# A change to a kernel

A Trainium2 kernel in Tile for eight cores. Each change is traced through the code before it is run; then its result is given, and at the end why.

## The inputs

From the reference program:

~~~python
D_MODEL = 1024
BATCH = 1
SEQ = 512
DEPTH = 2
RW_HEADS = 8
RW_HEAD_DIM = 64
RW_WIDTH = RW_HEADS * RW_HEAD_DIM
RW_DECAY_RANK = 64
RW_ICLR_RANK = 64
RW_GATE_RANK = 160
RW_GN_EPS = 64e-5
RW_PROJ = 3 * RW_WIDTH + RW_DECAY_RANK + RW_ICLR_RANK + RW_GATE_RANK
SC_WIDTH = 512
SC_CONV = 3
SC_PROJ = 3 * SC_WIDTH
AB_PROJ = RW_PROJ + SC_PROJ
AB_OUT_IN = RW_WIDTH + SC_WIDTH
DIL_PATTERNS = ((128, 1), (512, 4), (2048, 16))
N_GROUPS = 3
DIL_HEADS = 8
DIL_HEAD_DIM = 64
DIL_WIDTH = DIL_HEADS * DIL_HEAD_DIM
DIL_PROJ = N_GROUPS * 3 * DIL_WIDTH
BLOCK = 128
N_BUCKETS = 32
MAX_DISTANCE = 2048
D_FF = 4 * D_MODEL
N_EVEN = (DEPTH + 1) // 2
N_ODD = DEPTH // 2
DEEPNORM_ALPHA = (2 * DEPTH) ** 0.25
DEEPNORM_BETA = (8 * DEPTH) ** -0.25
LN_EPS = 1e-5
kernel_name = 'hybrid_rwkv7_shortconv_dilated_attn_trunk'
_drawn_inputs = setup_float32
def setup_float32(seed: int = 0) -> dict:
    key = jax.random.key(0)
    ks = iter(jax.random.split(key, 32))
    D = D_MODEL
    def nrm(shape, s):
        return s * jax.random.normal(next(ks), shape, jnp.float32)
    return {
        'x': nrm((BATCH, SEQ, D), 1.0),
        'c': nrm((BATCH, D), 1.0),
        'ada_w': nrm((DEPTH, D, 6 * D), 0.1 * D ** -0.5),
        'ada_b': nrm((DEPTH, 6 * D), 0.01),
        'ln_g': 1.0 + nrm((DEPTH, 2, D), 0.02),
        'ln_b': nrm((DEPTH, 2, D), 0.02),
        'ab_w_in': nrm((N_EVEN, D, AB_PROJ), D ** -0.5),
        'rw_mu': jax.random.uniform(next(ks), (N_EVEN, RW_PROJ), jnp.float32),
        'rw_w0': -2.0 + nrm((N_EVEN, RW_WIDTH), 1.0),
        'rw_w_up': nrm((N_EVEN, RW_DECAY_RANK, RW_WIDTH), RW_DECAY_RANK ** -0.5),
        'rw_a0': nrm((N_EVEN, RW_WIDTH), 0.5),
        'rw_a_up': nrm((N_EVEN, RW_ICLR_RANK, RW_WIDTH), RW_ICLR_RANK ** -0.5),
        'rw_g_up': nrm((N_EVEN, RW_GATE_RANK, RW_WIDTH), RW_GATE_RANK ** -0.5),
        'rw_k_k': 0.85 + nrm((N_EVEN, RW_WIDTH), 0.05),
        'rw_k_a': 1.0 + nrm((N_EVEN, RW_WIDTH), 0.05),
        'rw_r_k': nrm((N_EVEN, RW_HEADS, RW_HEAD_DIM), 0.1),
        'rw_lnx_g': 1.0 + nrm((N_EVEN, RW_WIDTH), 0.02),
        'rw_lnx_b': nrm((N_EVEN, RW_WIDTH), 0.02),
        'sc_conv_w': nrm((N_EVEN, SC_CONV, SC_WIDTH), SC_CONV ** -0.5),
        'ab_w_out': nrm((N_EVEN, AB_OUT_IN, D), DEEPNORM_BETA * AB_OUT_IN ** -0.5),
        'dil_w_qkv': nrm((N_ODD, D, DIL_PROJ), D ** -0.5),
        'dil_w_out': nrm((N_ODD, DIL_WIDTH, D), DEEPNORM_BETA * DIL_WIDTH ** -0.5),
        'rel_bias': nrm((N_BUCKETS, N_GROUPS * DIL_HEADS), 0.5),
        'mlp_w1': nrm((DEPTH, D, D_FF), D ** -0.5),
        'mlp_w2': nrm((DEPTH, D_FF, D), DEEPNORM_BETA * D_FF ** -0.5),
    }
def setup_float32(seed=0):
    import zlib
    import numpy as np
    out = dict(_drawn_inputs(seed))
    spreads = {}
    factors = {'ada_b': 4.023,
     'rw_w_up': 4.352,
     'rw_k_k': 123.112,
     'rw_k_a': 6.986,
     'rw_lnx_g': 77.726,
     'rw_lnx_b': 79.554}
    for name, (base, spread) in spreads.items():
        noise = np.random.default_rng([zlib.crc32(name.encode()), seed]).standard_normal(out[name].shape)
        drawn = base * np.exp(spread * noise) if base else spread * noise
        out[name] = jnp.asarray(drawn.astype(out[name].dtype))
    for name, factor in factors.items():
        out[name] = (out[name] * factor).astype(out[name].dtype)
    return out
def setup_inputs():
    return {k: jnp.asarray(v).astype(jnp.bfloat16) for k, v in setup_float32(0).items()}
~~~

## The kernel

This version passes the check below. Parts that the changes do not touch are left out, as marked.

~~~python
import math
from contextlib import ExitStack
import numpy as np
import ml_dtypes
import concourse.bass as bass
from concourse import mybir
from concourse.kernels.custom_comms.mesh import tile_mesh_allgather_device, tile_mesh_alltoall_device
F32 = mybir.dt.float32
BF = mybir.dt.bfloat16
U16 = mybir.dt.uint16
ALU = mybir.AluOpType
ACT = mybir.ActivationFunctionType
AX = mybir.AxisListType
GROUPS = [list(range(8))]
W8 = ("core_a", "core_b", "hbm")
ALPHA = 4.0 ** 0.25
LN_EPS = 1e-5
# ... lines 18 to 65 left out
def kernel(tc, ins, outs):
    nc = tc.nc
    PE, V, S, G, SY = nc.tensor, nc.vector, nc.scalar, nc.gpsimd, nc.sync
# ... lines 69 to 83 left out
    with ExitStack() as stack:
# ... lines 85 to 88 left out
        def T(shape, dt, name, tag=None, bufs=None):
            return pool[0].tile(shape, dt, name=name, tag=tag or name, bufs=bufs)
        def P(shape, dt, name):
            return sb.tile(shape, dt, name=name)
        def PS(name, dt=F32):
            return psp.tile([128, 512 if dt == F32 else 1024], dt, name=name, tag="ps")
        def mm(out, lhsT, rhs, start=True, stop=True):
            return PE.matmul(out, lhsT, rhs, start=start, stop=stop, skip_group_check=True)
# ... lines 97 to 109 left out
        SY.dma_start(out=ccol[:], in_=ins["c"][0].rearrange("(p a) -> p a", a=1))
        cb = P([128, 448], BF, "cb")
        S.dma_start(out=cb[:, 0:128], in_=c_bf[:, 0:128])
        ident, anti = cb[:, 0:128], cb[:, 128:256]
        bdones, bdC = cb[:, 256:384], cb[:, 384:448]
        ada1 = T([128, 2048], BF, "ada1")
        SY.dma_start(out=ada1[:], in_=ins["ada_w"][0, :, 0:2048])
        adab_r = T([96, 128], BF, "adab_r")
        SY.dma_start(out=adab_r[:], in_=ins["ada_b"][:, :].flatten().rearrange("(a p) -> a p", p=128))
# ... lines 119 to 121 left out
        S.dma_start(out=cb[:, 128:448], in_=c_bf[:, 128:448])
# ... lines 123 to 130 left out
        G.dma_start(out=vrow[3:5, :], in_=rmu[0, 1536:1792].rearrange("(a p) -> a p", p=128))
        G.dma_start(out=vrow[5:6, 0:32], in_=rmu[:, 1792:1824])
        for j, n in enumerate(("rw_w0", "rw_a0", "rw_k_k", "rw_k_a")):
            o_, i_ = dup(vrow[6 + j:7 + j, :], ins[n][:, :])
# ... lines 135 to 138 left out
        epsc = P([128, 4], F32, "epsc")
# ... lines 140 to 145 left out
        ones = P([128, 128], BF, "ones")
# ... lines 147 to 166 left out
        def behind(dma, inst):
            tc.add_manual_dep(
                dma.ins, inst.ins.name,
                mybir.DependencyInfo(mybir.DependencyClass.Sync, mybir.DependencyReason.DATA),
                reason="bulk loads follow the exchange",
            )
        w_lr = T([128, 8, 288], BF, "w_lr")
        wA = T([128, 8, 3, 128], BF, "wA")
        behind(SY.dma_start(out=w_lr[:, 0:4], in_=win[:, 0:4, 1536:1824]), gate1)
        SY.dma_start(out=w_lr[:, 4:8], in_=win[:, 4:8, 1536:1824])
        wup = T([128, 64], BF, "wup")
        SY.dma_start(out=wup[0:64, :], in_=ins["rw_w_up"][0])
        SY.dma_start(out=wup[64:128, :], in_=ins["rw_a_up"][0])
# ... lines 180 to 183 left out
        SY.dma_start(out=mk[:], in_=c_mk[:, :, :])
        vrow2 = T([8, 128], BF, "vrow2")
        G.memset(vrow2[:], 0.0)
        for j, src in enumerate((ins["rw_r_k"][0], ins["rw_lnx_g"][:, :], ins["rw_lnx_b"][:, :])):
            o_, i_ = dup(vrow2[j:j + 1, :], src)
            SY.dma_start(out=o_, in_=i_)
        SY.dma_start(out=vrow2[3:6, 64:128], in_=ins["sc_conv_w"][0])
        gup = T([128, 2, 64], BF, "gup")
        SY.dma_start(out=gup[:, 0, :], in_=ins["rw_g_up"][0, 0:128, :])
        SY.dma_start(out=gup[0:32, 1, :], in_=ins["rw_g_up"][0, 128:160, :])
        ada2 = T([128, 4096], BF, "ada2")
        SY.dma_start(out=ada2[:], in_=ins["ada_w"][0, :, 2048:6144])
        ada3 = T([128, 6144], BF, "ada3")
        SY.dma_start(out=ada3[:], in_=ins["ada_w"][1, :, :])
        lnr = P([64, 128], BF, "lnr")
        SY.dma_start(out=lnr[0:32, :], in_=ins["ln_g"][:, :, :].flatten().rearrange("(a p) -> a p", p=128))
        SY.dma_start(out=lnr[32:64, :], in_=ins["ln_b"][:, :, :].flatten().rearrange("(a p) -> a p", p=128))
        xo = T([64, 1024], BF, "xo")
        SY.dma_start(out=xo[:], in_=ins["x"][0, bass.ds(pid * 64, 64), :])
# ... lines 203 to 205 left out
        SY.dma_start(out=oh[:], in_=c_oh[:, :])
# ... lines 207 to 211 left out
        wout = P([128, 8, 1024], BF, "wout")
# ... lines 213 to 229 left out
        adab = P([128, 96], F32, "adab")
# ... lines 231 to 233 left out
        mod0 = P([128, 48], F32, "mod0")
        mod1 = P([128, 48], F32, "mod1")
# ... lines 236 to 283 left out
        def fill(n=None):
            for _ in range(len(fillers) if n is None else min(n, len(fillers))):
                fillers.pop(0)()
# ... lines 287 to 379 left out
        def prod(name, h, lhs, rhs, add=None, eng=None):
# ... lines 381 to 447 left out
        for h in R2:
            N8[h] = prod("N8", h, N4T[h], N4[h], eng=1)
# ... lines 450 to 453 left out
        for h in R2:
# ... lines 455 to 458 left out
            pks.append(pk[:].rearrange("p (c a t) -> p c a t", c=2, a=2))
        V.copy_predicated(AakT[0], mb(4), pks[0][:, :, 0, :])
        for h in R2:
            DT[h] = prod("DT", h, N8[h], D3T[h], D3T[h], eng=h)
# ... lines 463 to 465 left out
        ptk = [PS("p_tok", BF) for _ in R2]
        for h in R2:
            for c in range(2):
                cs = slice(c * 128, (c + 1) * 128)
                for j, src in enumerate((hp(AR, h)[:, c, 0, :], hp(Bt, h)[:, cs], hp(Kt, h)[:, cs])):
                    PE.transpose(ptk[h][:, (c * 3 + j) * 64:(c * 3 + j + 1) * 64], src, ident[HV[h][0]:HV[h][1], HV[h][0]:HV[h][1]])
        pvv = [ptk[h][:, 0:384].rearrange("p (c j d) -> p c j d", c=2, j=3) for h in R2]
        fill(2)
        for h in R2:
            Q[h] = prod("Q", h, DT[h], No[h])
            QT[h] = prod("QT", h, No[h], DT[h], eng=1)
        pvt = [PS("p_vt") for _ in R2]
# ... lines 478 to 480 left out
        for h in R2:
            S.copy(tok[h][:, :, 1:3, :], pvv[h][:, :, 1:3, :])
            V.tensor_copy(tok[h][:, :, 0, :], pvt[h][:, 0:128].rearrange("p (c d) -> p c d", c=2))
            V.tensor_copy(RHS[h][:, :, 0:64], pvv[h][:, :, 0, :])
        fill(1)
        for h in R2:
            Q2[h] = prod("Q2", h, QT[h], Q[h])
            Q2T[h] = prod("Q2T", h, Q[h], QT[h], eng=1)
# ... lines 489 to 492 left out
        fill()
        for h in R2:
            gateb = V.tensor_copy(RHS[h][:, :, 64:128], pav[:, h * 128:(h + 1) * 128].rearrange("p (c v) -> p c v", c=2))
        G.tensor_add(mgx[0:32, 1:512], mgx[0:32, 1:512], tgx[:, 0:511])
        for h in R2:
            X0[h] = prod("X0", h, DT[h], RHS[h], eng=h)
        p_m2 = PS("p_m2")
        parts = [(ada2, m, m) for m in range(32)] + [(ada3, m, 32 + m) for m in range(48)]
        for w_, m, o_ in parts:
            fillers.append(lambda w_=w_, m=m, o_=o_: mm(p_m2[:, o_:o_ + 1], w_[:, m * 128:(m + 1) * 128], cT[:]))
        mg0 = mixa(p_g0, 128, 4, "g0")
        tg0 = T([128, 512], BF, "shift_g0")
        S.activation(tg0[:], p_g0[:], ACT.Identity, scale=vec[:, 4:5])
        G.tensor_add(mg0[:, 1:512], mg0[:, 1:512], tg0[:, 0:511])
        fill(16)
        for h in R2:
# ... lines 509 to 514 stand in the diff
        sg0 = sigm(gs0[:], ge0[:], mg0[:], 128)
        sg1[0]()
        sg1[1]()
        pm = PS("p_m")
        ph = PS("p_h")
        py = PS("p_y")
        mm(ph[0:64, 0:256], zrow[:, 0:64], zrow[:, 0:256], True, False)
        mm(py[:, 0:256], zrow[:, 0:128], zrow[:, 0:256], True, False)
        for h in R2:
            X2[h] = prod("X2", h, Q2T[h], X1[h], X1[h], eng=h)
        for c in range(4):
            h, cc = divmod(c, 2)
            mm(ph[0:64, c * 64:(c + 1) * 64], tok[h][:, cc, 2, :], tok[h][:, cc, 0, :], False, False)
            mm(py[HV[h][0]:HV[h][1], cc * 128:(cc + 1) * 128], tok[h][:, cc, 0, :], ArkT[h][:, cc, :], False, False)
# ... lines 529 to 533 left out
        for h in R2:
            X3[h] = prod("X3", h, Q4T[h], X2[h], X2[h], eng=h)
# ... lines 536 to 538 left out
        hh_, b_, c_ = mrh[64:128, :], mkb[64:128, :], mvc[64:128, :]
        cvf = T([128, 4, 512], F32, "cvf")
        zc, t0, t1 = cvf[64:128, 0, :], cvf[64:128, 1, :], cvf[64:128, 2, :]
        with tc.high_priority(400):
            G.tensor_mul(zc, c_, hh_)
            G.tensor_scalar_mul(t0, zc, vec[64:128, 21:22])
            G.tensor_scalar_mul(t1[:, 1:512], zc[:, 0:511], vec[64:128, 20:21])
            G.tensor_add(t0[:, 1:512], t0[:, 1:512], t1[:, 1:512])
            G.tensor_scalar_mul(t1[:, 2:512], zc[:, 0:510], vec[64:128, 19:20])
            G.tensor_add(t0[:, 2:512], t0[:, 2:512], t1[:, 2:512])
            ycat = T([128, 8, 64], BF, "ycat")
            G.tensor_mul(ycat[64:128].rearrange("p s t -> p (s t)"), t0, b_)
        w1, w2 = [None, None], [None, None]
        def load_mlp(l, alloc, g_):
            w1[l] = alloc([128, 8, 512], BF, f"w1_{l}")
            d = SY.dma_start(out=w1[l][:], in_=ins["mlp_w1"][l].rearrange("(k p) n -> p k n", p=128))
            behind(d, g_)
            w2[l] = alloc([128, 4, 1024], BF, f"w2_{l}")
            d = SY.dma_start(out=w2[l][:], in_=ins["mlp_w2"][l].rearrange("(k p) n -> p k n", p=128))
            behind(d, g_)
        load_mlp(0, P, gateb)
# ... lines 560 to 562 left out
        pq = [PS("p_q") for _ in R2]
# ... lines 564 to 569 left out
        def trans(c):
            m_ = pm[0:64, c * 64:(c + 1) * 64]
            mm(m_, xw(c), tok[c // 2][:, c % 2, 1, :], True, False)
            mm(m_, ident[0:64, 0:64], ident[0:64, 0:64], False, True)
        def query(c):
            h, cc = divmod(c, 2)
            q_ = pq[h][0:64, cc * 128:(cc + 1) * 128]
            mm(q_, xw(c), ArbT[h][:, cc, :], True, False)
            mm(q_, ident[HV[h][0]:HV[h][1], HV[h][0]:HV[h][1]], hp(AR, h)[:, cc, 1, :], False, True)
        def yout(c, lhs, rhs, stop):
            h, cc = divmod(c, 2)
            mm(py[HV[h][0]:HV[h][1], cc * 128:(cc + 1) * 128], lhs, rhs, False, stop)
# ... lines 582 to 587 left out
        V.scalar_tensor_tensor(gd[:, 1:2], Lx[0:64, 256:257], Lx[0:64, 192:193], lsh[:, 0:1], ALU.subtract, ALU.add)
        V.tensor_sub(gd[:, 2:3], lsh[:, 1:2], lsh[:, 0:1])
        S.activation(gc[:], gd[:], ACT.Exp, scale=-CDEC)
# ... lines 591 to 594 left out
        S.copy(MT[:, 1:3, :], pm[0:64, 64:192].rearrange("p (c k) -> p c k", c=2))
# ... lines 596 to 598 left out
        S.copy(QyT[:, 0, 128:256], pq[0][0:64, 128:256])
# ... lines 600 to 602 left out
        S.copy(QyT[:, 1, :], pq[1][0:64, 0:256])
# ... lines 604 to 608 left out
        sg1[2]()
        for f_ in sg0:
            f_()
        fill(20)
# ... lines 613 to 622 stand in the diff
        V.tensor_copy(lnc[:], p[:, 0:64])
        for a_ in (16, 32, 40, 56, 64, 80, 88):
            V.tensor_scalar_add(adab[:, a_:a_ + 8], adab[:, a_:a_ + 8], 1.0)
        aff = []
        for n_ in range(4):
            t = P([128, 4, 8], F32, f"aff_{n_}")
            g_, b_ = lnc[:, n_ * 8:n_ * 8 + 8], lnc[:, 32 + n_ * 8:40 + n_ * 8]
            V.tensor_scalar_mul(t[:, 2, :], g_, ALPHA)
            V.tensor_scalar_mul(t[:, 3, :], b_, ALPHA)
            if n_ == 3:
# ... lines 633 to 638 stand in the diff
            hs = slice(h * 256, (h + 1) * 256)
            mm(pg[lo:hi, 256:512], gup[:, 0, :], gs0[:, hs], True, False)
            mm(pg[lo:hi, 256:512], gup[0:32, 1, :], gs1[:, hs], False, True)
        gate = T([128, 256], F32, "gate")
        V.tensor_copy(gate[:], pg[:, 256:512])
        pe2 = PS("p_e2")
        mm(pe2[:, 0:256], bdones, ysq[:])
        p = PS("p_xo", BF)
        for k in range(8):
# ... lines 648 to 653 stand in the diff
        S.mul(xa[:].rearrange("p k t -> p (k t)"), p_xo[:, 0:512], ALPHA)
        gy = T([128, 256], F32, "gy")
        V.scalar_tensor_tensor(gy[:], py[:, 0:256], vec[:, 17:18], gate[:], ALU.mult, ALU.mult)
        gbon = T([128, 256], F32, "gbon")
        V.scalar_tensor_tensor(gbon[:], bon[:], vec[:, 18:19], gate[:], ALU.add, ALU.mult)
        V.tensor_mul(gy[:], gy[:], gvr[:])
        for h, (lo, hi) in enumerate(HV):
# ... lines 661 to 677 stand in the diff
        phase.close()
        pool[0] = stack.enter_context(tc.sbuf_pool(name="post", bufs=1, reuse_waits="tile"))
        wq = T([128, 8, 9, 64], BF, "wq")
        wqv = ins["dil_w_qkv"][0].rearrange("(k p) n -> p k n", p=128)
# ... lines 682 to 729 stand in the diff
                po = PS("p_o")
                for j in range(2):
                    n = 2 * q + j
                    for r in range(8):
                        mm(po[:, j * 64:(j + 1) * 64], w[0:kp, r, n * 128:(n + 1) * 128], src[0:kp, r, :], r == 0, r == 7)
                for j in range(2):
                    n = 2 * q + j
# ... lines 737 to 796 stand in the diff
                    pys[n] = PS("p_y2")
                for k in ks:
                    mm(pys[n][:], w2[l][:, k, n * 128:(n + 1) * 128], hT[:, k, :], k == 0, k == 3)
            def evac(n):
                q, j = divmod(n, 2)
                o, i_ = yss[q][:, :, j, :], pys[n][:].rearrange("p (s t) -> p s t", s=8)
                sc = mod[:, 40 + n:41 + n]
                if n == 7:
                    S.activation(o[:, 0:5], i_[:, 0:5], ACT.Copy, scale=sc)
                    V.tensor_scalar_mul(o[:, 5:8], i_[:, 5:8], sc)
                elif j:
                    S.activation(o, i_, ACT.Copy, scale=sc)
                else:
                    V.tensor_scalar_mul(o, i_, sc)
# ... lines 811 to 859 stand in the diff
            offs = ((0, 383), (383, 255), (638, 255))
            for g, (o_, n_) in enumerate(offs):
                p = PS("p_hv")
                mm(p[0:1, 0:n_], rb33[:, g:g + 1], oh[:, o_:o_ + n_])
                V.tensor_copy(hvs[:, o_:o_ + n_], p[0:1, 0:n_])
                SY.dma_start(out=hv[g:g + 1, 0:n_], in_=hvs[:, o_:o_ + n_])
            hva = hv[:, :]
            for j, (g, o_) in enumerate(((0, 0), (0, 128), (1, 0), (2, 0))):
# ... lines 868 to 907 stand in the diff
            (0, 0, ((0, 0), (1, 1), (2, 2), (3, 3))),
            (0, 1, ((1, 0), (2, 1), (3, 2))),
            (1, 2, ((0, 0), (1, 1), (2, 2), (3, 3))),
            (2, 3, ((0, 0), (1, 1), (2, 2), (3, 3))),
# ... lines 912 to 917 left out
        vtk = T([128, 12, 128], BF, "vtk")
        G.memset(vtk[:, :, 64:128], 1.0)
        def score(si):
            g, hk, prs = SETS[si]
            n = len(prs)
            p = PS("p_s")
            mm(p[:, 0:n * 128].rearrange("p (b t) -> p b t", b=n), H[:, hk, :], anti.unsqueeze(1).to_broadcast([128, n, 128]), True, False)
            for j, (qb, kb) in enumerate(prs):
                mm(p[:, j * 128:(j + 1) * 128], blk_(f"q{g}", qb), blk_(f"k{g}", kb), False, j == n - 1)
            V.reduce_max(mx[:, si, 4 - n:4], p[:, 0:n * 128].rearrange("p (b t) -> p b t", b=n), AX.X)
        def row(g):
# ... lines 929 to 931 left out
            dv = perm(prow[g][0:1, :], g)
            for b in range(4):
                rhs = ident.rearrange("p (l r) -> p l r", r=4) if g == 2 else ident
                mm(dv[:, b], mxb[:, si, b:b + 1], rhs)
        ptt = {}
        def score_t(si):
            g, hk, prs = SETS[si]
            n = len(prs)
            p = PS("p_t")
            ptt[si] = p
            mm(p[:, 0:n * 128].rearrange("p (b t) -> p b t", b=n), anti, H[:, hk, :].unsqueeze(1).to_broadcast([128, n, 128]), True, False)
            for j, (qb, kb) in enumerate(prs):
                mm(p[:, j * 128:(j + 1) * 128], blk_(f"k{g}", kb), blk_(f"q{g}", qb), False, False)
        pt = {}
        def expo(si):
# ... lines 947 to 949 left out
            mv = perm(nM[:], g)
            if g == 2:
                mm(p[:, 0:512].rearrange("p (m l r) -> p m l r", m=4, r=4), ones[0:1, :], mv, False, True)
            else:
# ... lines 954 to 967 stand in the diff
            for j, (qb, kb) in enumerate(prs):
                pb_ = pt[si][:, j * 128:(j + 1) * 128]
# ... lines 970 to 1021 stand in the diff
            hs = slice(h * 256, (h + 1) * 256)
# ... lines 1023 to 1033 stand in the diff
        for hf in range(2):
            pf = PS("p_f", BF)
            for j in range(4):
                PE.transpose(pf[0:64, j * 128:(j + 1) * 128], u[:, 4 * hf + j, :], ident)
            if hf:
                S.copy(fin[hf][:], pf[0:64, 0:512])
            else:
                V.tensor_copy(fin[hf][:], pf[0:64, 0:512])
            send(hf, fg[hf][:], fin[hf][:], "repeat", "R p f -> S p R f")
        wait(0)
        wait(1)
        done()
        sched.__exit__(None, None, None)
        o = outs[0][0] if len(outs[0].shape) == 3 else outs[0]
        for hf in range(2):
            (SY if hf else S).dma_start(
                out=o[:, hf * 512:(hf + 1) * 512].rearrange("(r t) n -> t r n", r=8), in_=fg[hf][:]
            )
~~~

## The check

Each version is built for the chip and then run in the instruction-level simulator with its race detector on. The run must end, and the outputs must be finite and agree with the reference within bounds. A version can fail by a data race, a semaphore race, a deadlock, NaN or inf, wrong values, a read of memory that it has not written, or a refusal by the build. The simulator fills memory that was never written with NaN and refuses most reads of bytes that still belong to an earlier tile. Tile gives a tile its slot at its first write; tiles of one tag take their slots in the order in which the code first writes them, while other ready work may be reordered; a deadlock over slots is found when the kernel is built. The race detector takes semaphore waits and drains, with what follows from them, as order. Queue order serves between TensorE's matmuls and transposes, except in the row-tile case below; on another engine it does not order a compute instruction's write after an earlier compute instruction's read, whatever the distance. It also counts as data races, when nothing orders them, two engines on one PSUM bank and 32-partition quadrant, reads included; two matmuls from different row tiles of one tiling mode into one bank and quadrant; and two Pool instructions in which different Q7 cores both read or both write the same 16 partitions, the cores being counted from each operand's start partition. A wait on an engine's compute instruction covers its earlier compute instructions. Most reads of SBUF or PSUM bytes last written under another tensor's name are refused, padding included.

## Change 1, to the kernel above

~~~diff
--- before.py
+++ after.py
@@ -509,6 +509,11 @@
             Q4T[h] = prod("Q4T", h, Q2[h], Q2T[h], eng=1)
         for h in R2:
             X1[h] = prod("X1", h, QT[h], X0[h], X0[h], eng=h)
+        fill(16)
+        ms2 = P([128, 80], F32, "ms2")
+        V.tensor_copy(ms2[:, 0:32], p_m2[:, 0:32])
+        mg2 = P([128, 8, 32], F32, "mg2")
+        tile_mesh_allgather_device(tc, mg2[:], ms2[:, 0:32], "R p f -> S p R f", replica_groups=GROUPS)
         rk = T([128, 256], BF, "rk")
         V.scalar_tensor_tensor(rk[:], rS[:], vec[:, 16:17], kh[:], ALU.mult, ALU.mult)
         sg1 = sigm(gs1[:], ge1[:], mgx[0:32, :], 32)
@@ -613,10 +618,9 @@
         for c in (1, 2, 3):
             yout(c, Zs[:, c, :], QyT[:, c // 2, c % 2 * 128:(c % 2 + 1) * 128], True)
         fill()
-        ms2 = P([128, 80], F32, "ms2")
-        V.tensor_copy(ms2[:], p_m2[:, 0:80])
-        mg2 = P([128, 8, 80], F32, "mg2")
-        tile_mesh_allgather_device(tc, mg2[:], ms2[:], "R p f -> S p R f", replica_groups=GROUPS)
+        V.tensor_copy(ms2[:, 32:80], p_m2[:, 32:80])
+        mg3 = P([128, 8, 48], F32, "mg3")
+        tile_mesh_allgather_device(tc, mg3[:], ms2[:, 32:80], "R p f -> S p R f", replica_groups=GROUPS)
         p = PS("p_ln", BF)
         PE.transpose(p[:, 0:64], lnr[:], ident[0:64, 0:64])
         lnc = P([128, 64], F32, "lnc")
@@ -633,6 +637,42 @@
                 V.tensor_copy(t[:, 0, :], g_)
                 V.tensor_copy(t[:, 1, :], b_)
             aff.append(t)
+        def mod_in(mod_, mg, n_, a_):
+            V.reduce_sum(mod_, mg[:].rearrange("p r f -> p f r"), AX.X)
+            V.tensor_add(mod_, mod_, adab[:, a_:a_ + n_])
+        abk = [P([128, 8, 2], BF, f"abk{n_}") for n_ in range(3)]
+        def affine(n_, mod_, sc, sh):
+            t = aff[n_]
+            g_, b_ = lnc[:, n_ * 8:n_ * 8 + 8], lnc[:, 32 + n_ * 8:40 + n_ * 8]
+            V.tensor_mul(t[:, 0, :], g_, mod_[:, sc * 8:sc * 8 + 8])
+            V.tensor_mul(t[:, 1, :], b_, mod_[:, sc * 8:sc * 8 + 8])
+            V.tensor_add(t[:, 1, :], t[:, 1, :], mod_[:, sh * 8:sh * 8 + 8])
+            V.tensor_scalar_mul(abk[n_][:, :, 0], t[:, 0, :], -1.0)
+            V.tensor_copy(abk[n_][:, :, 1], t[:, 1, :])
+        mod_in(mod0[:, 16:48], mg2, 32, 16)
+        affine(0, mod0, 4, 3)
+        ccol_ = [P([128, 4, 128], BF, "cc0"), P([128, 5, 128], BF, "cc1")]
+        for t in ccol_:
+            G.memset(t[:], 0.0)
+        crow = [P([128, 512], BF, "crow0"), P([128, 576], BF, "crow1")]
+        def shift_rows(n_, wide, blk_w):
+            nb = 5 if wide else 4
+            cc, out_ = ccol_[wide], crow[wide]
+            p = PS("p_cor")
+            for m in range(nb):
+                for k in range(8):
+                    w_ = blk_w(k, m)
+                    mm(p[0:w_.shape[-1], 2 * m:2 * m + 2], w_, abk[n_][:, k, :], k == 0, k == 7)
+            cv = cc[:].rearrange("p m (a b) -> p m a b", a=2)[:, :, :, 0]
+            V.tensor_copy(cv[:, 0:4], p[:, 0:8].rearrange("p (m a) -> p m a", a=2))
+            if wide:
+                V.tensor_copy(cv[0:64, 4], p[0:64, 8:10])
+            p = PS("p_crt", BF)
+            for m in range(nb):
+                n = 64 if m == 4 else 128
+                PE.transpose(p[:, m * 128:m * 128 + n], cc[0:n, m, :], ident[0:n, 0:n])
+            S.copy(out_[:], p[:, 0:out_.shape[-1]])
+            return out_
         ysq = T([128, 256], BF, "ysq")
         S.activation(ysq[:], py[:, 0:256], ACT.Square)
         for h, (lo, hi) in enumerate(HV):
@@ -648,6 +688,8 @@
             PE.transpose(p[:, k * 64:(k + 1) * 64], xo[:, k * 128:(k + 1) * 128], ident[0:64, 0:64])
         xa = P([128, 8, 64], BF, "xa0")
         p_xo = p
+        zmov = P([128, 512], BF, "zmov")
+        G.memset(zmov[:], 0.0)
         gvr = T([128, 256], F32, "gvr")
         S.activation(gvr[:], pe2[:, 0:256], ACT.Ln, bias=epsc[:, 1:2], scale=1.0 / 64.0)
         S.activation(gvr[:], gvr[:], ACT.Exp, scale=-0.5)
@@ -661,17 +703,7 @@
             V.tensor_add(
                 ycat[0:64, 4 * h:4 * h + 4, :].rearrange("p s t -> p (s t)"), gy[lo:hi, :], gbon[lo:hi, :]
             )
-        def mod_in(mod_, lo, n_, a_):
-            V.reduce_sum(mod_, mg2[:, :, lo:lo + n_].rearrange("p r f -> p f r"), AX.X)
-            V.tensor_add(mod_, mod_, adab[:, a_:a_ + n_])
-        def affine(n_, mod_, sc, sh):
-            t = aff[n_]
-            g_, b_ = lnc[:, n_ * 8:n_ * 8 + 8], lnc[:, 32 + n_ * 8:40 + n_ * 8]
-            V.tensor_mul(t[:, 0, :], g_, mod_[:, sc * 8:sc * 8 + 8])
-            V.tensor_mul(t[:, 1, :], b_, mod_[:, sc * 8:sc * 8 + 8])
-            V.tensor_add(t[:, 1, :], t[:, 1, :], mod_[:, sh * 8:sh * 8 + 8])
-        mod_in(mod0[:, 16:48], 0, 32, 16)
-        affine(0, mod0, 4, 3)
+        corr0 = shift_rows(0, 0, lambda k, m: w1[0][:, k, m * 128:(m + 1) * 128])
         sched.__exit__(None, None, None)
         yR = P([128, 8, 64], BF, "yR")
         tile_mesh_alltoall_device(tc, yR[:], ycat[:], replica_groups=GROUPS)
@@ -682,48 +714,94 @@
         dwo = T([64, 8, 1024], BF, "dwo")
         sched = tc.manual_schedule(engines={ENG.PE, ENG.Activation, ENG.DVE})
         sched.__enter__()
-        zmov = T([128, 512], BF, "zmov")
-        G.memset(zmov[:], 0.0)
         def warm(n):
             p = PS("p_warm")
             for _ in range(n):
                 mm(p[:], onesD[:], zmov[:])
         def stat(st, rsq, k):
             mm(st[:, 0:128], onesD[:], rsq[:, k].rearrange("p a t -> p (a t)"), k == 0, k == 7)
-        def layer_norm(st, rsq, idx, nwarm):
-            warm(nwarm)
-            ms = T([128, 64], F32, f"ln_m{idx}")
+        def own_norm(rsq, ms, rs, idx):
+            d = T([128, 8, 64], BF, f"ln_d{idx}", "ln_d")
+            V.tensor_sub(d[:], rsq[:, :, 0, :], ms[:].unsqueeze(1).to_broadcast([128, 8, 64]))
+            z = T([128, 8, 64], BF, f"ln_z{idx}", "ln_z")
+            return d, z
+        def affine_to(o, z, af, j, ks):
+            for k in ks:
+                if k % 2:
+                    S.activation(o[:, k, :], z[:, k, :], ACT.Identity, bias=af[:, j + 1, k:k + 1], scale=af[:, j, k:k + 1])
+                else:
+                    V.tensor_scalar(o[:, k, :], z[:, k, :], af[:, j, k:k + 1], af[:, j + 1, k:k + 1], ALU.mult, ALU.add)
+        def moments(st, epsv, idx):
+            msq = T([128, 64], F32, f"ln_q{idx}", "ln_q")
+            S.activation(msq[:], st[:, 0:64], ACT.Square)
+            vr = T([128, 64], F32, f"ln_v{idx}", "ln_v", 2)
+            V.tensor_sub(vr[:], st[:, 64:128], msq[:])
+            if epsv is None:
+                V.tensor_scalar(vr[:], vr[:], 0.0, LN_EPS, ALU.max, ALU.add)
+            else:
+                V.scalar_tensor_tensor(vr[:], vr[:], 0.0, epsv[:], ALU.max, ALU.add)
+            lv = T([128, 64], F32, f"ln_l{idx}", "ln_l")
+            S.activation(lv[:], vr[:], ACT.Ln)
+            ms = T([128, 64], F32, f"ln_m{idx}", "ln_m")
             V.tensor_copy(ms[:], st[:, 0:64])
-            vr = T([128, 64], F32, f"ln_v{idx}")
-            V.scalar_tensor_tensor(vr[:], ms[:], -1.0, ms[:], ALU.mult, ALU.mult)
-            V.tensor_add(vr[:], vr[:], st[:, 64:128])
-            V.tensor_scalar_max(vr[:], vr[:], 0.0)
-            rs = T([128, 64], BF, f"ln_r{idx}")
-            S.activation(vr[:], vr[:], ACT.Ln, bias=epsc[:, 0:1])
-            S.activation(rs[:], vr[:], ACT.Exp, scale=-0.5)
-            d = T([128, 8, 64], BF, f"ln_d{idx}")
-            V.tensor_sub(d[:], rsq[:, :, 0, :], ms[:].unsqueeze(1).to_broadcast([128, 8, 64]))
-            z = T([128, 8, 64], BF, f"ln_z{idx}")
-            u = T([128, 8, 64], BF, f"ln_u{idx}")
-            xa = T([128, 8, 64], BF, f"xa{idx + 1}") if idx < 3 else None
-            V.tensor_mul(z[:, 0:2], d[:, 0:2], rs[:].unsqueeze(1).to_broadcast([128, 2, 64]))
-            af = aff[idx]
-            def aff_v(o, k, j):
-                V.tensor_scalar(o[:, k, :], z[:, k, :], af[:, j, k:k + 1], af[:, j + 1, k:k + 1], ALU.mult, ALU.add)
-            def aff_s(o, k, j):
-                S.activation(o[:, k, :], z[:, k, :], ACT.Identity, bias=af[:, j + 1, k:k + 1], scale=af[:, j, k:k + 1])
-            aff_v(u, 0, 0)
-            aff_s(u, 1, 0)
-            V.tensor_mul(z[:, 2:8], d[:, 2:8], rs[:].unsqueeze(1).to_broadcast([128, 6, 64]))
-            for k in (2, 4, 6):
-                aff_v(u, k, 0)
-                aff_s(u, k + 1, 0)
-            if xa is not None:
-                for k in (0, 2, 4, 6):
-                    aff_v(xa, k, 2)
-                    aff_s(xa, k + 1, 2)
-            return u, xa
+            return ms, vr, lv
+        def exchange(n, shared):
+            cm = tc.collective(replica_groups=GROUPS, shared_outs=shared, sems=n)
+            cc = cm.__enter__()
+            incs = {}
+            def send(q, o_, i_, kind, pat):
+                incs[q] = cc.remote_dma_broadcast_einops(o_, i_, remote_sem=cc.sems[q], **{kind: pat})
+            def wait(q):
+                cc.wait_inc(cc.sems[q], incs[q], acquire=[shared[q]])
+            return send, wait, lambda: cm.__exit__(None, None, None)
+        class Next:
+            def __init__(self, idx, base, scaled):
+                self.idx, self.base, self.scaled = idx, base, scaled
+                self.gs = [T([128, 8, 2, 64], BF, f"ug{idx}_{q}", f"ug{q}", 2) for q in range(4)]
+                self.svg = T([128, 8, 64], BF, f"svg{idx}", "svg", 2)
+                self.shared = [g_[:] for g_ in self.gs] + [self.svg[:]]
+                if scaled:
+                    self.fg = T([128, 8, 64], BF, f"fgt{idx}", "fgt")
+                    self.shared.append(self.fg[:])
+                self.ra = T([128, 8, 64], BF, f"ra{idx}", "ra", 2)
+                self.sv = T([128, 64], BF, f"sv{idx}", "sv", 2)
+            def link(self, send, wait, done):
+                self.send, self.wait, self.done, self.seen = send, wait, done, set()
+            def piece(self, q, src):
+                a_ = aff[self.idx][:, 0, 2 * q:2 * q + 2].unsqueeze(2).to_broadcast([128, 2, 64])
+                V.tensor_mul(self.ra[:, 2 * q:2 * q + 2], src, a_)
+                self.send(self.base + q, self.gs[q][:], self.ra[:, 2 * q:2 * q + 2], "repeat", "R p f t -> S p R f t")
+            def ug(self, k):
+                if k // 2 not in self.seen:
+                    self.seen.add(k // 2)
+                    self.wait(self.base + k // 2)
+                return self.gs[k // 2][:, :, k % 2, :]
+            def close(self, st, rsq, epsv):
+                idx, b_ = self.idx, self.base
+                ms, vr, lv = moments(st, epsv, idx)
+                V.tensor_copy(self.sv[0:64, :], ms[0:64, :])
+                S.activation(self.sv[64:128, :], lv[64:128, :], ACT.Exp, scale=0.5)
+                self.send(b_ + 4, self.svg[:], self.sv[:], "repeat", "R p f -> S p R f")
+                rs = T([128, 64], BF, f"ln_r{idx}", "ln_r", 2)
+                S.activation(rs[:], lv[:], ACT.Exp, scale=-0.5)
+                if self.scaled:
+                    self.send(b_ + 5, self.fg[:], rs[:], "repeat", "R p f -> S p R f")
+                    self.wait(b_ + 5)
+                self.wait(b_ + 4)
+                d, z = own_norm(rsq, ms, rs, idx)
+                V.tensor_mul(z[:], d[:], rs[:].unsqueeze(1).to_broadcast([128, 8, 64]))
+                xa = T([128, 8, 64], BF, f"xa{idx + 1}")
+                affine_to(xa, z, aff[idx], 2, range(8))
+                if self.scaled:
+                    return xa, None
+                xs = T([128, 8, 64], BF, f"xs{idx}", "xs")
+                V.tensor_mul(xs[:], xa[:], vr[:].unsqueeze(1).to_broadcast([128, 8, 64]))
+                ev_ = T([128, 64], F32, f"epsv{idx}", "epsv")
+                V.scalar_tensor_tensor(ev_[:], vr[:], LN_EPS, vr[:], ALU.mult, ALU.mult)
+                return xs, ev_
         def out_proj(src, w, kp, mod, idx, xa):
+            nx = Next(idx, 0, False)
+            nx.link(*exchange(len(nx.shared), nx.shared))
             rsq = T([128, 8, 2, 64], BF, f"rsq{idx}", "rsq", 2)
             st = PS("p_st")
             for q in range(4):
@@ -737,60 +815,54 @@
                     V.scalar_tensor_tensor(
                         rsq[:, n, 0, :], po[:, j * 64:(j + 1) * 64], mod[:, 16 + n:17 + n], xa[:, n, :], ALU.mult, ALU.add
                     )
+                nx.piece(q, rsq[:, 2 * q:2 * q + 2, 0, :])
                 S.activation(rsq[:, 2 * q:2 * q + 2, 1, :], rsq[:, 2 * q:2 * q + 2, 0, :], ACT.Square)
                 if q:
                     stat(st, rsq, 2 * q - 2)
                     stat(st, rsq, 2 * q - 1)
-            stat(st, rsq, 6)
-            stat(st, rsq, 7)
-            return layer_norm(st, rsq, idx, 11)
-        def exchange(n, shared):
-            cm = tc.collective(replica_groups=GROUPS, shared_outs=shared, sems=n)
-            cc = cm.__enter__()
-            incs = {}
-            def send(q, o_, i_, kind, pat):
-                incs[q] = cc.remote_dma_broadcast_einops(o_, i_, remote_sem=cc.sems[q], **{kind: pat})
-            def wait(q):
-                cc.wait_inc(cc.sems[q], incs[q], acquire=[shared[q]])
-            return send, wait, lambda: cm.__exit__(None, None, None)
-        def gather(u, idx):
-            gs = [T([128, 8, 2, 64], BF, f"ug{idx}_{q}", f"ug{q}", 2) for q in range(4)]
-            send, wait, done = exchange(4, [g_[:] for g_ in gs])
-            for q in range(4):
-                send(q, gs[q][:], u[:, 2 * q:2 * q + 2, :], "repeat", "R p f t -> S p R f t")
-                if q:
-                    wait(q - 1)
-            wait(3)
-            done()
-            return lambda k: gs[k // 2][:, :, k % 2, :]
-        def mlp(u, xa, l, mod, idx, beside=None):
-            ug = gather(u, idx)
+            def tail():
+                stat(st, rsq, 6)
+                stat(st, rsq, 7)
+                return nx.close(st, rsq, None)
+            return nx, tail
+        def mlp(nx, tail, l, mod, idx, corr, beside=None, after=None):
+            ug = nx.ug
             hps = [PS("p_h1") for _ in range(4)]
             def fc1(m, k):
-                return mm(hps[m][:].rearrange("p (r t) -> p r t", r=8), w1[l][:, k, m * 128:(m + 1) * 128], ug(k), k == 0, k == 7)
+                return mm(hps[m][:].rearrange("p (r t) -> p r t", r=8), w1[l][:, k, m * 128:(m + 1) * 128], ug(k), k == 0, False)
             hT = T([128, 4, 512], BF, f"hT{idx}", "hT")
             hr = T([128, 4, 512], BF, f"hr{idx}", "hr")
-            def act(m):
+            def piece(q, ms_):
+                for m in ms_:
+                    for k in (2 * q, 2 * q + 1):
+                        g_ = fc1(m, k)
+                return g_
+            piece(0, range(4))
+            xs, epsv = tail()
+            piece(1, range(4))
+            g_ = piece(2, range(4))
+            if beside:
+                beside(g_)
+            for m in range(4):
+                piece(3, (m,))
+                mm(hps[m][:], corr[:, m * 128:(m + 1) * 128], nx.svg[:].rearrange("p r t -> p (r t)"), False, True)
                 S.activation(hr[:, m, :], hps[m][:], ACT.Relu)
                 V.tensor_mul(hT[:, m, :], hr[:, m, :], hr[:, m, :])
-            for k in range(8):
-                for m in (0, 1):
-                    g_ = fc1(m, k)
-            if beside:
-                beside(g_)
-            for m in (0, 1):
-                act(m)
-            for m in (2, 3):
-                for k in range(8):
-                    fc1(m, k)
-                act(m)
+            nx.done()
             rsq = T([128, 8, 2, 64], BF, f"rsq{idx}", "rsq", 2)
             pr = PS("p_r")
             st = PS("p_st")
-            mm(pr[:], ident, xa[:].rearrange("p k t -> p (k t)"), True, False)
+            mm(pr[:], ident, xs[:].rearrange("p k t -> p (k t)"), True, False)
             yss = [T([128, 8, 2, 64], BF, f"ys{idx}_{q}", f"ys{q}") for q in range(4)]
             yrs = [T([128, 8, 2, 64], BF, f"yr{idx}_{q}", f"yr{q}") for q in range(4)]
-            send, wait, done = exchange(4, [t[:] for t in yrs])
+            shared = [t[:] for t in yrs]
+            nn = None
+            if after:
+                nn = Next(idx, 4, True)
+                shared = shared + nn.shared
+            send, wait, done = exchange(len(shared), shared)
+            if nn:
+                nn.link(send, wait, done)
             pys = {}
             def fc2(n, ks):
                 if n not in pys:
@@ -811,49 +883,69 @@
                 if j:
                     send(q, yrs[q][:], yss[q][:], "rearrange", "R p S f t -> S p R f t")
             def fold(q):
+                wait(q)
                 sl = pr[:, q * 128:(q + 1) * 128]
                 for r in range(8):
                     mm(sl, ident, yrs[q][:, r].rearrange("p f t -> p (f t)"), False, r == 7)
                 slv = sl.rearrange("p (f t) -> p f t", f=2)
-                V.tensor_copy(rsq[:, 2 * q:2 * q + 2, 0, :], slv)
-                S.activation(rsq[:, 2 * q:2 * q + 2, 1, :], slv, ACT.Square)
+                rq = rsq[:, 2 * q:2 * q + 2]
+                if nn:
+                    nn.piece(q, slv)
+                    S.copy(rq[:, :, 0, :], slv)
+                else:
+                    V.tensor_copy(rq[:, :, 0, :], slv)
+                S.activation(rq[:, :, 1, :], slv, ACT.Square)
             fc2(0, (0, 1, 2))
             fc2(1, (0, 1, 2))
             fc2(0, (3,))
             evac(0)
             fc2(1, (3,))
             evac(1)
-            for n in range(2, 6):
+            for n in range(2, 5):
                 fc2(n, range(4))
                 evac(n)
-                if n == 3:
-                    wait(0)
-            wait(1)
             fold(0)
+            fc2(5, range(4))
+            evac(5)
             fc2(6, range(4))
             evac(6)
+            fold(1)
             fc2(7, range(4))
             evac(7)
-            fold(1)
-            wait(2)
-            wait(3)
-            done()
             stat(st, rsq, 0)
             stat(st, rsq, 1)
-            fold(2)
             stat(st, rsq, 2)
             stat(st, rsq, 3)
-            warm(3)
+            fold(2)
+            if after:
+                after(0, nn)
+            else:
+                warm(4)
             stat(st, rsq, 4)
             stat(st, rsq, 5)
             fold(3)
+            if after:
+                after(1, nn)
             stat(st, rsq, 6)
             stat(st, rsq, 7)
-            return layer_norm(st, rsq, idx, 11 if idx < 3 else 0)
-        u, xa = out_proj(yR, wout, 128, mod0, 0, xa)
+            if nn:
+                xa, _ = nn.close(st, rsq, epsv)
+                return nn, xa
+            done()
+            ms, vr, lv = moments(st, epsv, idx)
+            rs = T([128, 64], BF, f"ln_r{idx}", "ln_r", 2)
+            S.activation(rs[:], lv[:], ACT.Exp, scale=-0.5)
+            d, z = own_norm(rsq, ms, rs, idx)
+            u = T([128, 8, 64], BF, f"ln_u{idx}")
+            V.tensor_mul(z[:, 0:2], d[:, 0:2], rs[:].unsqueeze(1).to_broadcast([128, 2, 64]))
+            affine_to(u, z, aff[idx], 0, (0, 1))
+            V.tensor_mul(z[:, 2:8], d[:, 2:8], rs[:].unsqueeze(1).to_broadcast([128, 6, 64]))
+            affine_to(u, z, aff[idx], 0, range(2, 8))
+            return u, None
+        nx, tail = out_proj(yR, wout, 128, mod0, 0, xa)
         H = P([128, 4, 128], BF, "Hank")
         def load_qkv(g_):
-            mod_in(mod1[:], 32, 48, 48)
+            mod_in(mod1[:], mg3, 48, 48)
             affine(1, mod1, 1, 0)
             affine(2, mod1, 4, 3)
             hvs = P([1, 893], BF, "hvs")
@@ -868,40 +960,59 @@
                 SY.dma_start(out=H[:, j, :], in_=bass.AP(hva.tensor, hva.offset + g * 512 + o_, [(1, 128), (1, 128)]))
             for j in range(9):
                 behind(SY.dma_start(out=wq[:, :, j, :], in_=wqv[:, :, bass.ds(pid * 64 + j * 512, 64)]), g_)
-        u, xa = mlp(u, xa, 0, mod0, 1, load_qkv)
-        ug = gather(u, 2)
+            behind(SY.dma_start(out=dwo[:], in_=ins["dil_w_out"][0].rearrange("(r p) n -> p r n", p=64)), g_)
+            load_mlp(1, T, g_)
         SL = {"q0": (0, 0), "q1": (0, 1), "k0": (1, 0), "k1": (1, 1), "q2": (2, 0), "v0": (2, 1), "k2": (3, 0), "v1": (3, 1), "v2": (4, 0)}
         names = [["q0", "q1"], ["k0", "k1"], ["q2", "v0"], ["k2", "v1"], ["v2"]]
+        qkv = T([128, 5, 512], BF, "qkv")
+        col = {"q": 0, "k": 1, "v": 2}
+        pts = {}
+        qk = {n: qkv[hf * 64:hf * 64 + 64, j, :] for n, (j, hf) in SL.items()}
+        corq = [None]
+        def proj(nn, j, q):
+            if j not in pts:
+                pts[j] = PS("p_qkv")
+            for k in (2 * q, 2 * q + 1):
+                for hf, n in enumerate(names[j]):
+                    w_ = wq[:, k, int(n[1]) * 3 + col[n[0]], :]
+                    l_ = mm(pts[j][hf * 64:hf * 64 + 64, :].rearrange("p (r t) -> p r t", r=8), w_, nn.ug(k), k == 0, False)
+            return l_
+        def shift(nn, j):
+            for hf, n in enumerate(names[j]):
+                i_ = int(n[1]) * 3 + col[n[0]]
+                mm(pts[j][hf * 64:hf * 64 + 64, :], corq[0][:, i_ * 64:(i_ + 1) * 64], nn.svg[:].rearrange("p r t -> p (r t)"), False, True)
+        def after(step, nn):
+            if step == 0:
+                for j in range(5):
+                    proj(nn, j, 0)
+                corq[0] = shift_rows(1, 1, lambda k, m: wq[:, k, :, :].rearrange("p a d -> p (a d)")[:, m * 128:min(m * 128 + 128, 576)])
+            else:
+                for j in range(4):
+                    proj(nn, j, 1)
+        nx, xa = mlp(nx, tail, 0, mod0, 1, corr0, load_qkv, after)
+        fg = nx.fg[:].rearrange("p r t -> p (r t)")
         def perm(ap, g):
             if g == 0:
                 return ap.rearrange("p (b t) -> p b t", b=4)
             if g == 1:
                 return ap.rearrange("p (l r) -> p r l", r=4)
             return ap.rearrange("p (l m r) -> p m l r", m=4, r=4)
-        qkv = T([128, 5, 512], BF, "qkv")
-        col = {"q": 0, "k": 1, "v": 2}
-        pts = {}
-        qk = {n: qkv[hf * 64:hf * 64 + 64, j, :] for n, (j, hf) in SL.items()}
-        def proj(j, ks):
-            if j not in pts:
-                pts[j] = PS("p_qkv")
-            for k in ks:
-                for hf, n in enumerate(names[j]):
-                    w_ = wq[:, k, int(n[1]) * 3 + col[n[0]], :]
-                    l_ = mm(pts[j][hf * 64:hf * 64 + 64, :].rearrange("p (r t) -> p r t", r=8), w_, ug(k), k == 0, k == 7)
-            return l_
-        def take(n):
+        def slot(ap, g):
+            return ap.rearrange("p (m l r) -> p m l r", m=4, r=4) if g == 2 else ap.rearrange("p (b t) -> p b t", b=4)
+        def views(n):
             j, hf = SL[n]
             g = int(n[1])
-            src = perm(pts[j][hf * 64:hf * 64 + 64, :], g)
-            dst = qk[n]
-            dv = dst.rearrange("p (m l r) -> p m l r", m=4, r=4) if g == 2 else dst.rearrange("p (b t) -> p b t", b=4)
-            if n[0] == "q":
+            ps_ = slice(hf * 64, hf * 64 + 64)
+            return slot(qk[n], g), perm(pts[j][ps_, :], g), perm(fg[ps_, :], g)
+        def take(n):
+            dv, src, f_ = views(n)
+            if n == "q2":
                 S.mul(dv, src, 0.125)
-            elif n[0] == "k":
-                V.tensor_copy(dv, src)
+                V.tensor_mul(dv, dv, f_)
+            elif n[0] == "q":
+                V.scalar_tensor_tensor(dv, src, 0.125, f_, ALU.mult, ALU.mult)
             else:
-                S.copy(dv, src)
+                V.tensor_mul(dv, src, f_)
         def blk_(n, b):
             return qk[n][:, b * 128:(b + 1) * 128]
         SETS = (
@@ -954,14 +1065,18 @@
                 mm(p[:, 0:n * 128].rearrange("p (b t) -> p b t", b=n), ones[0:1, :], mv[:, 4 - n:4], False, True)
             pt[si] = T([128, 512], BF, f"pt{si}")
             S.activation(pt[si][:, 0:n * 128], p[:, 0:n * 128], ACT.Exp)
-        def tokmaj(gs_, eng):
+        def tokmaj(gs_):
             p = PS("p_vt", BF)
             for i_, g in enumerate(gs_):
                 hf = SL[f"v{g}"][1]
                 for b in range(4):
                     PE.transpose(p[:, (i_ * 4 + b) * 64:(i_ * 4 + b + 1) * 64], blk_(f"v{g}", b), ident[hf * 64:hf * 64 + 64, hf * 64:hf * 64 + 64])
             n = 4 * len(gs_)
-            eng(vtk[:, gs_[0] * 4:gs_[0] * 4 + n, 0:64], p[:, 0:n * 64].rearrange("p (a d) -> p a d", d=64))
+            o_, i_ = vtk[:, gs_[0] * 4:gs_[0] * 4 + n, 0:64], p[:, 0:n * 64].rearrange("p (a d) -> p a d", d=64)
+            if gs_[0] < 2:
+                V.tensor_mul(o_, i_, ftk[:, gs_[0] * 4:gs_[0] * 4 + n].unsqueeze(2).to_broadcast([128, n, 64]))
+            else:
+                V.tensor_copy(o_, i_)
         def weigh(si):
             g, hk, prs = SETS[si]
             ov = perm(po[:, :], g)
@@ -970,52 +1085,64 @@
                 if g == 2:
                     pb_ = pb_.rearrange("p (l r) -> p l r", r=4)
                 mm(ov[:, qb], vtk[:, g * 4 + kb, :], pb_, False, si == 3)
-        for k in range(8):
-            proj(0, (k,))
-            proj(1, (k,))
+        for q in (2, 3):
+            for j in (0, 1):
+                proj(nx, j, q)
+        nx.done()
+        for j in (0, 1):
+            shift(nx, j)
         take("q0")
         take("k0")
+        for q in (2, 3):
+            for j in (2, 3):
+                proj(nx, j, q)
+        shift(nx, 2)
+        shift(nx, 3)
+        for n in ("v0", "v1"):
+            dv, src, _ = views(n)
+            S.copy(dv, src)
+        score(0)
         take("q1")
         take("k1")
-        proj(2, range(8))
-        score(0)
         score(1)
         V.tensor_max(mx[:, 0, 1:4], mx[:, 0, 1:4], mx[:, 1, 1:4])
-        take("q2")
-        take("v0")
-        o_last = proj(3, range(8))
-        score(2)
-        take("k2")
-        take("v1")
         score_t(0)
         score_t(1)
+        take("q2")
+        take("k2")
+        score(2)
         row(0)
         S.mul(nr[:], prow[0][0:1, :], -1.0)
+        score(3)
+        score_t(2)
+        score_t(3)
         row(1)
-        score(3)
         V.scalar_tensor_tensor(nr[:], prow[1][0:1, :], -1.0, nr[:], ALU.mult, ALU.min)
-        score_t(2)
         row(2)
-        proj(4, range(0, 4))
         V.scalar_tensor_tensor(nM[:], prow[2][0:1, :], -1.0, nr[:], ALU.mult, ALU.min)
-        score_t(3)
+        for q in range(1, 4):
+            o_last = proj(nx, 4, q)
+        shift(nx, 4)
+        ftk = T([128, 8], F32, "ftk")
+        pft = PS("p_ft")
+        for g in range(2):
+            fv = perm(fg[0:1, :], g)
+            for b in range(4):
+                mm(pft[:, g * 4 + b:g * 4 + b + 1], fv[:, b], ones[0:1, 0:1])
+        S.copy(ftk[:], pft[:, 0:8])
         expo(0)
         expo(1)
         expo(2)
         expo(3)
-        proj(4, range(4, 8))
-        tokmaj((0, 1), V.tensor_copy)
+        take("v2")
+        tokmaj((0, 1))
+        tokmaj((2,))
         po = PS("p_pv")
         mm(po[:, :], zrow[:, 0:128], zrow[:], True, False)
         weigh(0)
-        V.tensor_copy(qk["v2"].rearrange("p (m l r) -> p m l r", m=4, r=4), perm(pts[4][0:64, :], 2))
         weigh(1)
         weigh(2)
-        tokmaj((2,), V.tensor_copy)
         weigh(3)
-        d = SY.dma_start(out=dwo[:], in_=ins["dil_w_out"][0].rearrange("(r p) n -> p r n", p=64))
-        behind(d, o_last)
-        load_mlp(1, T, o_last)
         rd = T([64, 512], F32, "rd")
         oT = T([64, 8, 64], BF, "oT")
         for h in range(2):
@@ -1023,11 +1150,12 @@
             S.activation(rd[:, hs], po[64:128, hs], ACT.Ln)
             S.activation(rd[:, hs], rd[:, hs], ACT.Exp, scale=-1.0)
             V.tensor_mul(oT[:].rearrange("p s t -> p (s t)")[:, hs], po[0:64, hs], rd[:, hs])
-        warm(9)
+        corr1 = shift_rows(2, 0, lambda k, m: w1[1][:, k, m * 128:(m + 1) * 128])
+        warm(5)
         oR = T([64, 8, 64], BF, "oR")
         tile_mesh_alltoall_device(tc, oR[:], oT[:], replica_groups=GROUPS)
-        u, xa = out_proj(oR, dwo, 64, mod1, 2, xa)
-        u, xa = mlp(u, xa, 1, mod1, 3)
+        nx, tail = out_proj(oR, dwo, 64, mod1, 2, xa)
+        u, xa = mlp(nx, tail, 1, mod1, 3, corr1)
         fin = [T([64, 512], BF, f"fin{hf}") for hf in range(2)]
         fg = [T([64, 8, 512], BF, f"fg{hf}") for hf in range(2)]
         send, wait, done = exchange(2, [t[:] for t in fg])
~~~

### Trace

1. Hunks in order.
- 509: a second `fill(16)`, then `ms2[:, 0:32]` from `p_m2`, new `mg2 [128,8,32]`, first allgather.
- 613: `ms2[:, 32:80]`, new `mg3 [128,8,48]`, second allgather.
- 633: `mod_in`, `affine` move up; new `abk`, `cc0/cc1`, `crow0/crow1`, `shift_rows` (PSUM `p_cor`, `p_crt`).
- 648: `zmov` and its memset move up.
- 661: `corr0 = shift_rows(0, ...)`.
- 682: `layer_norm` becomes `moments`, `own_norm`, `affine_to`, `Next`; tags `ug{q}`, `svg`, `ra`, `sv`, `fgt`, `ln_*`, `xs`, `epsv`.
- 737: `out_proj` sends pieces; `gather` goes; `mlp` exchanges up to 10 semaphores.
- 811: `fold` waits for itself; `after` hook; new tail.
- 868: earlier `dwo` and `load_mlp(1)`; `proj`, `shift`, `take` with `fg`.
- 954 to 1023: `tokmaj` scales by `ftk`; attention order changes; `corr1`.

2. Early modulation. Are columns 0..31 of `p_m2` written by the first copy? The list `parts` puts `(ada2, m, m)` for m 0..31 first, appended after a bare `fill()` emptied the list. `fill(16)` pops 0..15, the added one pops 16..31, in order from `pop(0)`. Column 31 is written. Each `mm` there has start=True, which the Trainium skill says clears bank bits but not data, so later columns do not damage earlier ones. The second copy follows `fill()`, which drains 32..79.

3. Indices: `mod_in(mod0[:, 16:48], mg2, 32, 16)` adds `adab[:, 16:48]`; `mod_in(mod1[:], mg3, 48, 48)` adds `adab[:, 48:96]`. Widths 32 and 48 match the gathered tiles. The `+1.0` on `adab` and the `lnc` copy precede. The second `ms2` write touches bytes 128..319 per partition, disjoint from the first gather's source. Closed.

4. `shift_rows`. For m=0 the columns are 0:2, for m=4 8:10 with 64 rows. Each group of eight k finishes before the next start. `cv` picks columns 0 and 64 of each 128 block, so `cc` holds -w·a at column 0 and w·b at 64, zeros elsewhere from `G.memset(t[:], 0.0)`. After transposition, row 0 and row 64 of `crow` carry them. The wide case transposes `cc[0:64, 4, :]` to `p[:, 512:576]`, inside the 1024 BF columns, and `out_` is 576 wide. Every read byte is written. The matching operand `svg` has ms in rows 0..63 and exp(0.5 lv) in 64..127, so the product is -m(w·a)+s(w·b). Correct.

5. Is the deferred normalisation algebra right? The fc1 sum is w·(a r), plus the shift, giving s·h. ReLU and square give s²h². The residual is `xs = xa*vr` with vr=s² including eps, so the sum is the true one times s². The next variance needs eps·s⁴: `ev_ = (vr*LN_EPS)*vr`. `moments` adds `epsv` after max with 0. Closed. For the second layer norm, `scaled` sends exp(-0.5 lv) as `fg`, and q, k, v are multiplied by it.

6. Semaphore indices. In `out_proj`, base 0: gs at 0..3, svg at 4; `len(nx.shared)` is 5. In `mlp` with `after`: yrs 0..3, gs 4..7, svg 8, fg 9; the exchange has 10. `self.wait(b_ + 5)` is 9, `self.wait(b_ + 4)` is 8. `ug` waits once per quarter through `seen`. Every index has one send. First trip: send(0) at evac(1), before `fold(0)` after evac(4). Middle: send(2) at evac(5), fold(2) after evac(7). Last: send(3) at evac(7), fold(3) last. The piece sends 4, 5, 6 precede `after(0)`, which waits only for 4; `after(1)` waits for 5; 6 and 7 are waited in the loop `for q in (2, 3)` before `nx.done()`. No core waits on a send placed later in the same program, so no cycle.

7. Do collectives overlap? `nx.done()` in `mlp` comes before its `exchange`; the ten-way exchange is closed before the `oR` alltoall. `load_qkv` now runs inside an open collective, but opens none. Its DMAs depend on `g_`, a matmul of quarter 2, whose wait follows sends already made. Closed.

8. Buffer reuse. `ug{q}` has two slots: idx 0, idx 1, idx 2. idx 2 takes idx 0's slot, whose readers finished in the first mlp. `svg`, `ra`, `sv` also have two. `fgt` is used once. `yr{q}` of idx 3 reuses idx 1's after the fold. `ln_d`, `ln_z`, `xs` have one slot with strictly sequential uses. The `ln_v` slot of idx 0 is read by `xs` and `ev_` before idx 2 takes it. `crow0` is rewritten for `corr1` after the first mlp's matmuls. Closed.

9. PSUM slots at `after(0)`. Live: `pr`, `st` (first written by `stat(st, rsq, 0)`), five `p_qkv`, then `p_cor`: eight. All `p_y2` are evacuated before. `p_crt` is a ninth tile, but its transposes read `cc`, which is copied from `p_cor`, so `p_cor` is released first, by DVE work that depends on nothing later on PE. Must allocation be a ring? In the passing code `pr` stays live over eight `p_y2`, so a ring of eight would block there; slots come from free ones. The count of `psp` is on a left-out line; eight banks is what fits. During attention: at `score_t(1)`, with q1 and k1 taken, pts 2, 3, 4, one `p_s`, two `p_t`, six. Later pts 4, four `p_t`, a row tile or two. Closed given eight.

10. Accumulation. `proj` starts at k=0 for both halves, partitions 0..63 and 64..127; the Trainium skill puts the zero region at bank times written quadrants, so neither clears the other. The groups stay open across other banks only. `shift` ends each. j=0..3 receive q=0,1 in `after` and 2,3 later; j=4 receives 0, then 1..3. Eight k each, complete.

11. PE row tiles. `p_crt` mixes K=128 and K=64, both starting at row 0; `p_ft` uses K=1 at partition 0. `tokmaj((0, 1))` takes v0 and v1, both hf 1; v2 is hf 0 in its own tile. No two row tiles of one mode meet in a bank.

12. Operands. `V.tensor_mul(dv, src, f_)` has one PSUM input and an SBUF one on the same start partition. `moments` reads `st` once per instruction. q2 runs ScalarE then VectorE in place with three free dimensions. The new `cc` memsets and the moved `zmov` memset on Pool are on 128 partitions in SBUF.

13. v0 and v1 are copied unscaled and multiplied by `ftk` in token order. `fv[:, b]` under `perm(..., 1)` selects tokens 4l+b, the same order as block b of v1. v2 is scaled in `take`. `views` binds `fg` late, but the name is reassigned only after all takes. Closed.

14. Attention order: `nr` is set from row 0, then row 1, `nM` from row 2, before `expo(0)`. `row(2)` follows `score(3)`; `vtk` is filled before `weigh(0)`.

15. Accuracy: pieces are sent as bf16 before normalisation, a relative rounding like that of the normalised ones; mean and std in bf16 multiply modest corrections. Some loss, not obviously beyond bounds.

16. Space: four unshared sets of layer-norm tiles become shared tags, offsetting `svg`, `ra`, `crow` and `cc`; no total can be formed.

17. Weighing. No fault was found. The riskiest new access is `p_crt`, ninth in line at `after(0)`, closed by `V.tensor_copy(cv[:, 0:4], ...)` and the copy after it, which release `p_cor`. Remaining doubt lies in the hidden bank count, ten semaphores in one collective, and bf16 rounding. The forecast is a pass.

Verdict before the run: it passes the check (chance of passing: 73 in 100).

### Result

The version passed the check.

## Why change 1 passed

A near version failed with a data race:

~~~text
concourse.bass_interp.WorkerRaceCondition: Worker process crashed during simulation: 1 (exit code 1), 2 (exit code 1), 3 (exit code 1), 4 (exit code 1), 5 (exit code 1), 6 (exit code 1), 7 (exit code 1)
Worker 1 raised bass_rust.RaceCondition: Multi-core race on ug0_0_1038: prior op issued by core 4, current op issued by core 0 (detected on core 0)
READ(ug0_0_1038) without proper synchronization with prior op WRITE(ug0_0_1038) that updates collective_4_88 to 2, but this READ only waited on collective_4_88 >= 0.
[cut]
~~~

From that version to this one:

~~~diff
--- before.py
+++ after.py
@@ -767,5 +767,5 @@
                 self.sv = T([128, 64], BF, f"sv{idx}", "sv", 2)
             def link(self, send, wait, done):
-                self.send, self.wait, self.done = send, wait, done
+                self.send, self.wait, self.done, self.seen = send, wait, done, set()
             def piece(self, q, src):
                 a_ = aff[self.idx][:, 0, 2 * q:2 * q + 2].unsqueeze(2).to_broadcast([128, 2, 64])
@@ -773,9 +773,10 @@
                 self.send(self.base + q, self.gs[q][:], self.ra[:, 2 * q:2 * q + 2], "repeat", "R p f t -> S p R f t")
             def ug(self, k):
+                if k // 2 not in self.seen:
+                    self.seen.add(k // 2)
+                    self.wait(self.base + k // 2)
                 return self.gs[k // 2][:, :, k % 2, :]
             def close(self, st, rsq, epsv):
                 idx, b_ = self.idx, self.base
-                for q in range(4):
-                    self.wait(b_ + q)
                 ms, vr, lv = moments(st, epsv, idx)
                 V.tensor_copy(self.sv[0:64, :], ms[0:64, :])
@@ -788,5 +789,4 @@
                     self.wait(b_ + 5)
                 self.wait(b_ + 4)
-                self.done()
                 d, z = own_norm(rsq, ms, rs, idx)
                 V.tensor_mul(z[:], d[:], rs[:].unsqueeze(1).to_broadcast([128, 8, 64]))
@@ -849,4 +849,5 @@
                 S.activation(hr[:, m, :], hps[m][:], ACT.Relu)
                 V.tensor_mul(hT[:, m, :], hr[:, m, :], hr[:, m, :])
+            nx.done()
             rsq = T([128, 8, 2, 64], BF, f"rsq{idx}", "rsq", 2)
             pr = PS("p_r")
@@ -1088,4 +1089,5 @@
             for j in (0, 1):
                 proj(nx, j, q)
+        nx.done()
         for j in (0, 1):
             shift(nx, j)
~~~

The likeliest place to break is the first read of a gathered quarter. `piece(0, range(4))` runs `fc1` on `ug(0)` and `ug(1)` before `tail()` reaches `close`.

The rule, from the tools' settled facts, is that `cc.wait_inc`, as this kernel calls it, holds nothing itself. It announces a count, and of the reads and writes of the `acquire` buffer only the later ones wait for it. A read placed before the announcement therefore does not wait for that count.

This version announces inside the read: `ug` tests `self.seen`, calls `self.wait(self.base + k // 2)`, then returns the slice. The first matmul of each quarter follows its announcement, in `fc1` and in `proj`. `seen` starts empty in `link` for each `Next`, and each quarter is announced once.

In the near version `ug` only returned the slice, and `close` announced all four quarters. `piece(0, ...)` came first, so nothing tied its reads to the arrival of the pushes. The message fits: a READ of `ug0_0_1038` on core 0 "only waited on collective_4_88 >= 0", while core 4's WRITE raises that semaphore to 2. The name points to quarter 0 of index 0; the matmul is likely `fc1` in `piece(0, ...)`, since the message does not name it. What stale bytes a chip would have read there was not run.

The trace in hindsight. The forecast was right, but step 17 named `p_crt` as the riskiest access. Step 6 touched the real one with "waits once per quarter through `seen`", without testing that the announcement precedes the first read.

Step 7 is loose in "Its DMAs depend on g_": in the printed lines of `load_qkv`, the stores to `hv` and the loads of `H` are not wrapped in `behind`. Only the `wq`, `dwo` and `load_mlp(1, T, g_)` loads take `g_`.

Step 2 is false in "which drains 32..79": the printed `fill(20)` stands before that bare `fill()` and pops 20 of those 48 columns first, so the bare call drains only the rest. All 48 are still issued before the second copy, so its conclusion holds.

The other numbers recount correctly, including ten semaphores, bytes 128..319 and eight PSUM tiles.

Step 9 rested on a left-out bank count and step 15 on a guess about rounding. The pass settles both for this check, along with the unformed space total of step 16.

To carry over. When a change moves reads of a gathered buffer ahead of the code that closes the exchange, check that the `wait_inc` acquiring that buffer stands in program order before its first read, since the call announces a count and binds later accesses of the buffer, not earlier ones.
